# RG-LRU gate stage: when its weights are claimed and when its matmuls, activations and closing scan are issued relative to the projection chunks

A Trainium2 kernel in Tile, reviewed for correctness before it was run.

## The reference

~~~python
import math
import jax, jax.numpy as jnp
from jax import lax
import numpy as np
D_MODEL = 1024
BATCH = 1
SEQ = 1024
DEPTH = 1
DEC_BATCH = 8
DEC_SEQ = 4
PAST_LEN = 4096
PAGE_SIZE = 128
N_HEADS = 8
KV_HEADS = 2
GROUP = N_HEADS // KV_HEADS
HEAD_DIM = 64
Q_W = N_HEADS * HEAD_DIM
KV_W = KV_HEADS * HEAD_DIM
WINDOW = 128
REL_BUCKETS = 32
REL_MAX_DIST = 128
D_RNN = D_MODEL
RNN_BLOCKS = 16
RNN_BS = D_RNN // RNN_BLOCKS
CONV_W = 4
RG_C = 8.0
D_FF = 4 * D_MODEL
PLE_DIM = 256
EPS = 1e-6
NEG_INF = -1e30
IN_SIZES = (Q_W, KV_W, KV_W, D_RNN, D_RNN, D_MODEL, D_MODEL)
IN_COLS = sum(IN_SIZES)
IN_SPLITS = [int(s) for s in np.cumsum(IN_SIZES)[:-1]]
kernel_name = "hybrid_swa_sink_rglru_decode_step"
def rmsnorm(x, g):
    xf = x.astype(jnp.float32)
    y = xf * lax.rsqrt(jnp.mean(xf * xf, axis=-1, keepdims=True) + EPS) * g.astype(jnp.float32)
    return y.astype(x.dtype)
def rel_bucket(dist):
    n = jnp.maximum(dist, 0)
    max_exact = REL_BUCKETS // 2
    nf = jnp.maximum(n, 1).astype(jnp.float32)
    large = max_exact + (jnp.log(nf / max_exact) / math.log(REL_MAX_DIST / max_exact)
                         * (REL_BUCKETS - max_exact)).astype(jnp.int32)
    large = jnp.minimum(large, REL_BUCKETS - 1)
    return jnp.where(n < max_exact, n, large)
def window_attend(q, k, v, key_valid, sinks, rel_bias):
    B, N, Tq, H, Dh = q.shape
    Tk = k.shape[2]
    qg = q.reshape(B, N, Tq, KV_HEADS, GROUP, Dh)
    logits = jnp.einsum('bnqkgd,bnskd->bnkgqs', qg, k).astype(jnp.float32) * (Dh ** -0.5)
    dist = jnp.arange(Tq)[:, None] + (Tk - Tq) - jnp.arange(Tk)[None, :]
    bias = rel_bias[rel_bucket(dist)].astype(jnp.float32)
    bias = jnp.transpose(bias, (2, 0, 1)).reshape(KV_HEADS, GROUP, Tq, Tk)
    mask = (dist >= 0) & (dist <= WINDOW)
    mask = mask & key_valid[:, None, None, None, :]
    logits = jnp.where(mask, logits + bias, NEG_INF)
    sink = sinks.astype(jnp.float32).reshape(KV_HEADS, GROUP, 1, 1)
    m = jnp.maximum(jnp.max(logits, axis=-1, keepdims=True), sink)
    e = jnp.exp(logits - m)
    probs = e / (jnp.sum(e, axis=-1, keepdims=True) + jnp.exp(sink - m))
    out = jnp.einsum('bnkgqs,bnskd->bnqkgd', probs.astype(v.dtype), v)
    return out.reshape(B, N, Tq, H * Dh)
def causal_conv(x, prev, w, b):
    T = x.shape[1]
    xp = jnp.concatenate([prev.astype(x.dtype), x], axis=1)
    y = b + sum(w[j] * xp[:, j:j + T] for j in range(CONV_W))
    return y, xp[:, -(CONV_W - 1):]
def rglru(x, h0, wa, ba, wx, bx, lam):
    B, T, _ = x.shape
    xb = x.reshape(B, T, RNN_BLOCKS, RNN_BS)
    r = jax.nn.sigmoid((jnp.einsum('btnd,nde->btne', xb, wa).reshape(B, T, D_RNN) + ba).astype(jnp.float32))
    i = jax.nn.sigmoid((jnp.einsum('btnd,nde->btne', xb, wx).reshape(B, T, D_RNN) + bx).astype(jnp.float32))
    log_a = -RG_C * jax.nn.softplus(-lam.astype(jnp.float32)) * r
    a = jnp.exp(log_a)
    bterm = jnp.sqrt(-jnp.expm1(2.0 * log_a)) * (i * x.astype(jnp.float32))
    bterm = bterm.at[:, 0].add(a[:, 0] * h0.astype(jnp.float32))
    def combine(c1, c2):
        a1, b1 = c1
        a2, b2 = c2
        return a1 * a2, a2 * b1 + b2
    _, h = lax.associative_scan(combine, (a, bterm), axis=1)
    return h, h[:, -1]
def layer(x, p, k_past, v_past, conv_prev, h0, rel_bias, lw):
    B, T, _ = x.shape
    xn = rmsnorm(x, lw['norm1_g'])
    proj = xn @ lw['w_in']
    q, k, v, xr, gr, ga_logit, gr_logit = jnp.split(proj, IN_SPLITS, axis=-1)
    q = rmsnorm(q.reshape(B, T, N_HEADS, HEAD_DIM), lw['q_norm_g'])
    k = rmsnorm(k.reshape(B, T, KV_HEADS, HEAD_DIM), lw['k_norm_g'])
    v = v.reshape(B, T, KV_HEADS, HEAD_DIM)
    if k_past is None:
        nb = T // WINDOW
        qb = q.reshape(B, nb, WINDOW, N_HEADS, HEAD_DIM)
        kb = k.reshape(B, nb, WINDOW, KV_HEADS, HEAD_DIM)
        vb = v.reshape(B, nb, WINDOW, KV_HEADS, HEAD_DIM)
        kk = jnp.concatenate([jnp.concatenate([jnp.zeros_like(kb[:, :1]), kb[:, :-1]], axis=1), kb], axis=2)
        vv = jnp.concatenate([jnp.concatenate([jnp.zeros_like(vb[:, :1]), vb[:, :-1]], axis=1), vb], axis=2)
        key_valid = (jnp.arange(nb)[:, None] > 0) | (jnp.arange(2 * WINDOW)[None, :] >= WINDOW)
        att = window_attend(qb, kk, vv, key_valid, lw['sinks'], rel_bias).reshape(B, T, Q_W)
        k_all, v_all = k, v
        conv_prev = jnp.zeros((B, CONV_W - 1, D_RNN), x.dtype)
        h0 = jnp.zeros((B, D_RNN), jnp.float32)
    else:
        k_all = jnp.concatenate([k_past.astype(k.dtype), k], axis=1)
        v_all = jnp.concatenate([v_past.astype(v.dtype), v], axis=1)
        key_valid = jnp.ones((1, k_all.shape[1]), bool)
        att = window_attend(q[:, None], k_all[:, None], v_all[:, None], key_valid,
                            lw['sinks'], rel_bias)[:, 0]
    new_k = k_all[:, -WINDOW:]
    new_v = v_all[:, -WINDOW:]
    xc, new_conv = causal_conv(xr, conv_prev, lw['conv_w'], lw['conv_b'])
    h, h_last = rglru(xc, h0, lw['rg_wa'], lw['rg_ba'], lw['rg_wx'], lw['rg_bx'], lw['rg_lambda'])
    rnn = (h.astype(x.dtype) * jax.nn.gelu(gr)) @ lw['w_o_rnn']
    mix = (jax.nn.sigmoid(ga_logit) * (att @ lw['w_o_attn']) + jax.nn.sigmoid(gr_logit) * rnn) @ lw['w_out']
    x = x + mix
    hmid = jax.nn.relu(rmsnorm(x, lw['norm2_g']) @ lw['w_up'])
    x = x + (hmid * hmid) @ lw['w_down']
    gate = jax.nn.sigmoid(rmsnorm(x, lw['ple_norm_g']) @ lw['w_ple_gate'])
    x = x + gate * (p.astype(x.dtype) @ lw['w_ple'])
    return x, new_k, new_v, new_conv, h_last
def setup_inputs(seed: int = 0) -> dict:
    key = jax.random.key(seed)
    ks = jax.random.split(key, 32)
    f32 = jnp.float32
    def nrm(k, shape, scale=1.0):
        return jax.random.normal(k, shape, f32) * scale
    def gain(k, n):
        return 1.0 + 0.02 * jax.random.normal(k, (DEPTH, n), f32)
    u = jax.random.uniform(ks[20], (DEPTH, D_RNN), f32, minval=0.9, maxval=0.999)
    a0 = u ** (1.0 / RG_C)
    return {
        'x_prompt': nrm(ks[0], (BATCH, SEQ, D_MODEL)),
        'x_sample': nrm(ks[1], (DEC_BATCH, DEC_SEQ, D_MODEL)),
        'cache_k_win': nrm(ks[2], (DEPTH, DEC_BATCH, WINDOW, KV_HEADS, HEAD_DIM)),
        'cache_v_win': nrm(ks[3], (DEPTH, DEC_BATCH, WINDOW, KV_HEADS, HEAD_DIM)),
        'state_conv': nrm(ks[4], (DEPTH, DEC_BATCH, CONV_W - 1, D_RNN)),
        'state_h': nrm(ks[5], (DEPTH, DEC_BATCH, D_RNN), 0.5),
        'p_prompt': nrm(ks[6], (DEPTH, BATCH, SEQ, PLE_DIM)),
        'p_sample': nrm(ks[7], (DEPTH, DEC_BATCH, DEC_SEQ, PLE_DIM)),
        'rel_bias': nrm(ks[8], (REL_BUCKETS, N_HEADS), 0.2),
        'norm1_g': gain(ks[9], D_MODEL),
        'w_in': nrm(ks[10], (DEPTH, D_MODEL, IN_COLS), D_MODEL ** -0.5),
        'q_norm_g': gain(ks[11], HEAD_DIM),
        'k_norm_g': gain(ks[12], HEAD_DIM),
        'sinks': nrm(ks[13], (DEPTH, N_HEADS), 0.5),
        'w_o_attn': nrm(ks[14], (DEPTH, Q_W, D_MODEL), Q_W ** -0.5),
        'conv_w': nrm(ks[15], (DEPTH, CONV_W, D_RNN), CONV_W ** -0.5),
        'conv_b': nrm(ks[16], (DEPTH, D_RNN), 0.02),
        'rg_wa': nrm(ks[17], (DEPTH, RNN_BLOCKS, RNN_BS, RNN_BS), RNN_BS ** -0.5),
        'rg_ba': nrm(ks[18], (DEPTH, D_RNN), 0.02),
        'rg_wx': nrm(ks[19], (DEPTH, RNN_BLOCKS, RNN_BS, RNN_BS), RNN_BS ** -0.5),
        'rg_bx': nrm(ks[21], (DEPTH, D_RNN), 0.02),
        'rg_lambda': jnp.log(a0) - jnp.log1p(-a0),
        'w_o_rnn': nrm(ks[22], (DEPTH, D_RNN, D_MODEL), D_RNN ** -0.5),
        'w_out': nrm(ks[23], (DEPTH, D_MODEL, D_MODEL), D_MODEL ** -0.5),
        'norm2_g': gain(ks[24], D_MODEL),
        'w_up': nrm(ks[25], (DEPTH, D_MODEL, D_FF), D_MODEL ** -0.5),
        'w_down': nrm(ks[26], (DEPTH, D_FF, D_MODEL), D_FF ** -0.5),
        'ple_norm_g': gain(ks[27], D_MODEL),
        'w_ple_gate': nrm(ks[28], (DEPTH, D_MODEL, D_MODEL), D_MODEL ** -0.5),
        'w_ple': nrm(ks[29], (DEPTH, PLE_DIM, D_MODEL), PLE_DIM ** -0.5),
    }
def reference(x_prompt, x_sample, cache_k_win, cache_v_win, state_conv, state_h, p_prompt, p_sample,
              rel_bias, norm1_g, w_in, q_norm_g, k_norm_g, sinks, w_o_attn, conv_w, conv_b,
              rg_wa, rg_ba, rg_wx, rg_bx, rg_lambda, w_o_rnn, w_out, norm2_g, w_up, w_down,
              ple_norm_g, w_ple_gate, w_ple):
    xp, xs = x_prompt, x_sample
    kp_l, vp_l, cp_l, hp_l, ksl, vsl, csl, hsl = [], [], [], [], [], [], [], []
    for i in range(DEPTH):
        lw = dict(norm1_g=norm1_g[i], w_in=w_in[i], q_norm_g=q_norm_g[i], k_norm_g=k_norm_g[i],
                  sinks=sinks[i], w_o_attn=w_o_attn[i], conv_w=conv_w[i], conv_b=conv_b[i],
                  rg_wa=rg_wa[i], rg_ba=rg_ba[i], rg_wx=rg_wx[i], rg_bx=rg_bx[i],
                  rg_lambda=rg_lambda[i], w_o_rnn=w_o_rnn[i], w_out=w_out[i], norm2_g=norm2_g[i],
                  w_up=w_up[i], w_down=w_down[i], ple_norm_g=ple_norm_g[i],
                  w_ple_gate=w_ple_gate[i], w_ple=w_ple[i])
        xp, kp, vp, cp, hp = layer(xp, p_prompt[i], None, None, None, None, rel_bias, lw)
        xs, kss, vss, css, hss = layer(xs, p_sample[i], cache_k_win[i], cache_v_win[i],
                                       state_conv[i], state_h[i], rel_bias, lw)
        kp_l.append(kp); vp_l.append(vp); cp_l.append(cp); hp_l.append(hp)
        ksl.append(kss); vsl.append(vss); csl.append(css); hsl.append(hss)
    return (xp, xs,
            jnp.stack(kp_l), jnp.stack(vp_l), jnp.stack(cp_l), jnp.stack(hp_l),
            jnp.stack(ksl), jnp.stack(vsl), jnp.stack(csl), jnp.stack(hsl))
_drawn_inputs = setup_inputs
def setup_inputs(seed=0):
    import zlib
    import numpy as np
    out = dict(_drawn_inputs(seed))
    spreads = {}
    factors = {'rel_bias': 4.062,
     'norm1_g': 2.838,
     'q_norm_g': 8.0,
     'k_norm_g': 3.1,
     'sinks': 54.423,
     'rg_ba': 8.0,
     'rg_bx': 8.0,
     'norm2_g': 3.349,
     'ple_norm_g': 64.0}
    for name, (base, spread) in spreads.items():
        noise = np.random.default_rng([zlib.crc32(name.encode()), seed]).standard_normal(out[name].shape)
        drawn = base * np.exp(spread * noise) if base else spread * noise
        out[name] = __import__('jax').numpy.asarray(drawn.astype(out[name].dtype))
    for name, factor in factors.items():
        out[name] = (out[name] * factor).astype(out[name].dtype)
    return out
~~~

## The kernel before

This version passed the check below.

Parts that the change does not touch are left out, as marked.

~~~python
import heapq
import math
from collections import deque
from contextlib import ExitStack
from itertools import chain
import numpy as np
import concourse.bass as bass
import concourse.tile as tile
from concourse import mybir
from concourse._compat import with_exitstack
F32 = mybir.dt.float32
F32R = mybir.dt.float32r
AF = mybir.ActivationFunctionType
ALU = mybir.AluOpType
P = 128
D = 1024
KT = D // P
NP = 1024
NB, NT = 8, 4
NS = NB * NT
T = NP + NS
CW = T // 3
CH = [(c * CW, CW) for c in range(3)]
TH, CQ = T // 2, T // 4
H, G, HD, WIN = 8, 2, 64, 128
QW, KVW = 512, 128
FF = 4096
PLE = 256
EPS = 1e-6
NEG = -1e30
UL = 384
OFF_K, OFF_V = QW, QW + KVW
OFF_XR = QW + 2 * KVW
OFF_GR, OFF_GA, OFF_GRL = OFF_XR + D, OFF_XR + 2 * D, OFF_XR + 3 * D
# ... lines 35 to 49 left out
class Flow:
    def __init__(self):
        self.now, self.count, self.queue = 0, 0, []
    def later(self, chunks, fn):
        heapq.heappush(self.queue, (self.now + chunks, self.count, fn))
        self.count += 1
    def run(self, steps, chunks=0):
        def resume():
            wait = next(steps, None)
            if wait is not None:
                self.later(wait, resume)
        self.later(chunks, resume)
    def step(self):
        self.now += 1
# ... lines 64 to 69 left out
def trunk(ctx: ExitStack, tc: tile.TileContext, I, O):
    nc = tc.nc
    PE, ACT, DVE, POOL, SP = nc.tensor, nc.scalar, nc.vector, nc.gpsimd, nc.sync
# ... lines 73 to 76 left out
    pool = lambda name, bufs=1, **kw: ctx.enter_context(tc.tile_pool(name=name, bufs=bufs, **kw))
# ... lines 78 to 81 left out
    first_ab, first_ce, early = (tc.tile_pool(name=n, bufs=1, side=s) for n, s in
# ... lines 83 to 86 left out
    class big:
        @staticmethod
        def tile(shape, dtype, tag, name):
            return homes[tag[0]].tile(shape, dtype, tag=tag, name=name)
    spill = pool("spill", space=bass.MemoryType.DRAM)
    single = ExitStack()
    pm = single.enter_context(tc.tile_pool(name="pm", bufs=4, space=bass.MemoryType.PSUM))
    po = single.enter_context(tc.tile_pool(name="po", bufs=4, space=bass.MemoryType.PSUM))
    def main_bank():
        return pm.tile([P, 512], F32, tag="m", name="m")
    def bank():
        return po.tile([P, 512], F32, tag="o", name="o")
    def chunk_tmp(tag):
        return late.tile([P, TH], F32, tag=tag, name=tag, bufs=2)
    coming, raws, ready = deque(), deque(), deque()
    def fetch():
        if coming:
            load, split = coming.popleft()
            raws.append((load(), split))
    def divide():
        if raws:
            raw, split = raws.popleft()
            ready.append(split(raw))
            fetch()
    def weights():
        divide()
        return ready.popleft()
    def split_w(raw, nk, low=DVE, high=ACT.copy):
        hi = wpool.tile([P, KT, P], F32R, tag="wh", name="wh")
        lo = wpool.tile([P, KT, P], F32R, tag="wl", name="wl")
# ... lines 117 to 119 left out
    def raw_tile():
        return wpool.tile([P, KT, P], F32, tag="wraw", name="wraw")
    def use_w(w, c0, nk=KT, r0=0, low=DVE, high=ACT.copy):
        def load():
            raw = raw_tile()
            SP.dma_start(raw[:, :nk, :], w[r0:r0 + nk * P, c0:c0 + P].rearrange("(k p) c -> p k c", p=P))
            return raw
        coming.append((load, lambda raw: split_w(raw, nk, low, high)))
    def use_w_q(w, j):
        def load():
# ... lines 130 to 133 left out
            return raw
        coming.append((load, lambda raw: split_w(raw, KT)))
    def use_w_att(w, c0):
        def load():
# ... lines 138 to 141 left out
            return raw
        coming.append((load, lambda raw: split_w(raw, 4)))
    def use_w_rg(j):
        def load():
# ... lines 146 to 152 left out
        def split(wr):
            rg = big.tile([P, 4, P], F32R, tag="d5", name="rg")
# ... lines 155 to 159 left out
    GA_ORDER = (5, 0, 6, 4, 1, 2, 3, 7)
# ... lines 161 to 184 left out
    def piece(w, xk, nk, c, epilogue, banks=main_bank):
        wh, wl = w
        t0, n = CH[c]
        ps = banks()[:, :n]
        product(ps, lambda k: (wh[:, k, :], wl[:, k, :]),
                lambda k: tuple(a[:, t0:t0 + n] for a in xk(k)), nk)
        epilogue(c, t0, n, ps)
    def linear(xk, nk, epilogue):
# ... lines 193 to 205 left out
    ident = const.tile([P, P], F32, name="ident")
    blk = const1.tile([P, P], F32R, name="blk")
# ... lines 208 to 210 left out
    xa = big.tile([P, KT, T], F32R, tag="a", name="xa")
    xb = big.tile([P, KT, T], F32R, tag="b", name="xb")
    g1 = big.tile([P, T], F32, tag="e5", name="g1")
# ... lines 214 to 217 left out
    cx = [big.tile([P, 4, T], F32, tag=f"c{i}", name=f"cx{i}") for i in range(2)]
    xin = [cx[1][:, t, :D] for t in range(4)]
    xin += [big.tile([P, T], F32, tag=f"e{t}", name="xt")[:, :D] for t in range(3)]
    xin += [cx[0][:, t, :D] for t in range(2)]
    squares = cx[0][:, 3, :D]
    xns = list(xin)
    xns[2] = cx[0][:, 2, :D]
    def load_x(t):
        t0, n = tiles[t]
        SP.dma_start(xin[t][:n], rows(xp, xs, t0, n))
    sums, root, tmp = (const1.tile([P, 9], F32, name=n) for n in ("sums", "root", "tmp"))
# ... lines 229 to 263 left out
    hg = const.tile([P, 2], F32, name="hg")
    qg, kg = hg[:, 0:1], hg[:, 1:2]
    sink = const.tile([P, H], F32, name="sink")
    vec = const.tile([P, 80], F32, name="vec")
    vec_at = {"g2": 0, "g3": 8, "cw": 16, "cb": 48, "ba": 56, "bx": 64, "lam": 72}
    def load_vectors():
        SP.dma_start(sink, I["sinks"][0].partition_broadcast(P))
        SP.dma_start(smask, I["c_smask"])
        vrow = const1.tile([P, P], F32, name="vrow")
# ... lines 273 to 281 left out
    qh = big.tile([P, 4, T], F32R, tag="c0", name="qh")
    ql = big.tile([P, 4, T], F32R, tag="c1", name="ql")
    kh = [big.tile([P, T], F32R, tag=f"d{g}", name=f"kh{g}") for g in range(G)]
    kl = [big.tile([P, T], F32R, tag=f"d{2 + g}", name=f"kl{g}") for g in range(G)]
    knew = const1.tile([P, NS], F32, name="knew")
    qnew = const1.tile([P, 4, NS], F32, name="qnew")
    vnew = const1.tile([NS, P], F32, name="vnew")
    def project_normalised(tag, gain, dest):
        raw = big.tile([P, T], F32, tag=tag, name="raw")
        def epilogue(c, t0, n, ps):
            i = project_normalised.count
            project_normalised.count += 1
            f = big.tile([P, 3, CW], F32, tag=("d6", "d7", "e4", "e5")[i % 2 if i < 4 else (i - 2) % 4], name="hn")
            parts = big.tile([P, 2, CW], F32R, tag=SQUARE_TAGS[i], name="parts")
# ... lines 296 to 316 left out
    SQUARE_TAGS = ("e3", "e7", "e3") + ("e0", "e1") * 4 + ("e0", "e7", "e2", "e7")
    def halves(g):
        return slice(g * HD, (g + 1) * HD), slice((1 - g) * HD, (2 - g) * HD)
    def put_k(c, t0, n, kn):
# ... lines 321 to 327 left out
        if c == 2:
            DVE.tensor_copy(knew, kn[:, n - NS:])
            flow.later(2, lambda: window_out(kn[:, n - NS - WIN:n - NS], knew, "k"))
    def window_out(last, new, which):
        ps = bank()
        PE.transpose(ps[:, :P], last, ident)
        PE.transpose(ps[:NS, P:2 * P], new, ident)
        w = const1.tile([P, 2, P], F32, tag="win", name="win", bufs=2)
# ... lines 336 to 343 left out
    s_dram = spill.tile([KT, P, T], F32, name="s_dram")
    def gate_r(j):
        st = stream.tile([P, T], F32, tag="st", name="sgr")
        linear(xnk, KT,
               lambda c, t0, n, ps: ACT.copy(st[:, t0:t0 + n], ps))
        SP.dma_start(s_dram[j], st)
    def put_q(j):
# ... lines 351 to 359 left out
    relb = const1.tile([64, H], F32, name="relb")
    POOL.memset(relb, 0.0)
    POOL.memset(relb[32:33, :], NEG)
    sel = stream.tile([64, UL], F32, tag="st", name="sel")
    by_dist = big.tile([H, UL], F32, tag="d4", name="by_dist")
    rev = spill.tile([H, P * UL], F32, name="rev")
    NK = WIN + NS
    smask = const1.tile([P, NS], F32, name="smask")
    sb = const1.tile([P, G, NK], F32, name="sb")
    sk = const1.tile([P, G], F32, name="sk")
# ... lines 370 to 377 left out
    def biases():
        for g in range(G):
            b = big.tile([P, 4, 2 * WIN], F32, tag=f"e{g}", name=f"bias{g}")
# ... lines 381 to 383 left out
        few = stream.tile([NT * 4, G, WIN + NT + 1], F32, tag="st", name="few")
# ... lines 385 to 388 left out
        each = stream.tile([NT * 4, NB, NT * 4], F32, tag="st", name="each")
# ... lines 390 to 399 left out
    vt = stream.tile([P, T], F32, tag="st", name="vt")
# ... lines 401 to 416 left out
    put_kraw = project_normalised("e6", kg, put_k)
    put_v = lambda c, t0, n, ps: ACT.copy(vt[:, t0:t0 + n], ps)
    held = []
    hold = lambda *a: held.append(a)
    def release(put):
        put(*held.pop(0))
# ... lines 423 to 432 left out
    roots(3, 6)
    w_k = ready.popleft()
    piece(w_k, xnk, KT, 0, hold)
    scaled(3)
    divide()
    w_v = ready.popleft()
    turned(3)
    POOL.tensor_scalar(qg, qg, -0.5 * HD ** -0.5, None, op0=ALU.mult)
# ... lines 441 to 473 left out
    vs = [big.tile([P, 8, P], F32R, tag=f"d{4 + g}", name="vs") for g in range(G)]
# ... lines 475 to 492 left out
    def attend():
        def logits(g, b):
# ... lines 495 to 498 left out
            m, nm, den, es = (const1.tile([P, 4], F32, tag=f"{n}{g}", name=n, bufs=2) for n in ("mx", "nm", "den", "es"))
            S = big.tile([P, 4, 2 * WIN], F32, tag=f"e{2 + g}", name="S")
# ... lines 501 to 521 left out
        def turn(g, b, S):
            ph = big.tile([P, 2, 512], F32R, tag=f"e{4 + 2 * g}", name="ph")
            pl = big.tile([P, 2, 512], F32R, tag=f"e{5 + 2 * g}", name="pl")
# ... lines 525 to 546 left out
        sums = big.tile([P, 4 * WIN], F32, tag="d7", name="sums")
        S = [None] * G
# ... lines 549 to 565 left out
    def attend_samples():
        ck = big.tile([P, NB, P], F32, tag="e7", name="ck")
        cv = big.tile([P, NB, P], F32, tag="e6", name="cv")
        SP.dma_start(ck, I["cache_k_win"][0].rearrange("s w g d -> w s (g d)"))
        SP.dma_start(cv, I["cache_v_win"][0].rearrange("s w g d -> w s (g d)"))
        e4 = big.tile([P, T], F32, tag="e4", name="e4")
        S = e4[:, :G * NK].rearrange("p (g k) -> p g k", g=G)
# ... lines 573 to 576 left out
        for g in range(G):
            go = slice(g * HD, (g + 1) * HD)
            z = big.tile([P, D], F32, tag=f"e{2 + g}", name="qz")
# ... lines 580 to 583 left out
            step = P + NT * 4
            for s in range(NB):
                POOL.tensor_copy(z[go, s * step:s * step + NT * 4].rearrange("p (t j) -> p t j", t=NT), src[:, s])
            qz.append(z)
        yield 2
        kt = big.tile([P, NB, P], F32, tag="e5", name="kt")
        for h in range(2):
            ps = bank()
            for s in range(4):
                PE.transpose(ps[:, s * P:(s + 1) * P], ck[:, 4 * h + s, :], ident)
            ACT.copy(kt[:, 4 * h:4 * h + 4, :], ps.rearrange("p (s w) -> p s w", s=4))
        yield 1
        m, nm, den, es = (const1.tile([P, G], F32, tag="s" + n, name=n) for n in ("mx", "nm", "den", "es"))
        for g in range(G):
            c = slice(g, g + 1)
            ps = bank()
            for s in range(NB):
                PE.matmul(ps[:, :WIN], qz[g][:, s * P:(s + 1) * P], kt[:, s, :], start=s == 0, stop=s == NB - 1)
            PE.matmul(ps[:, WIN:NK], qa[g], knew, start=True, stop=True)
            DVE.tensor_tensor_reduce(S[:, g, :], ps[:, :NK], sb[:, g, :], 1.0, sk[:, c],
                                     op0=ALU.add, op1=ALU.max, accum_out=m[:, c])
            DVE.tensor_scalar(nm[:, c], m[:, c], -1.0, None, op0=ALU.mult)
            ACT.activation(S[:, g, :], S[:, g, :], AF.Exp, bias=nm[:, c], accum_out=den[:, c])
            ACT.activation(es[:, c], sk[:, c], AF.Exp, bias=nm[:, c])
            DVE.tensor_tensor(den[:, c], den[:, c], es[:, c], op=ALU.add)
            DVE.reciprocal(den[:, c], den[:, c])
            DVE.tensor_scalar(S[:, g, :], S[:, g, :], den[:, c], None, op0=ALU.mult)
            yield 1 + g
        ps = bank()
        for g in range(G):
            PE.transpose(ps[:, g * P:(g + 1) * P], S[:, g, :WIN], ident)
            PE.transpose(ps[:NS, (2 + g) * P:(3 + g) * P], S[:, g, WIN:], ident)
        DVE.tensor_copy(pt, ps[:, :2 * P].rearrange("p (g k) -> p g k", g=G))
        DVE.tensor_copy(ptn[:NS], ps[:NS, 2 * P:].rearrange("p (g k) -> p g k", g=G))
        yield 1
        ps = bank()
        PE.matmul(ps[:, :2 * P], vnew, ptn[:NS], start=True, stop=True)
        pv = ps[:, 2 * P:].rearrange("p (g k) -> p g k", g=G)
        for s in range(NB):
            if s == NB // 2:
                yield 1
            PE.matmul(pv[:, :, s * 16:(s + 1) * 16], cv[:, s, :], pt[:, :, s * 16:(s + 1) * 16], start=True, stop=True)
        yield 1
        for g in range(G):
            go = slice(g * HD, (g + 1) * HD)
            at = ats[g]
            DVE.tensor_copy(at[go], ps[go, g * P:(g + 1) * P])
            DVE.tensor_tensor(at[go], at[go], pv[go, g], op=ALU.add)
        for g in range(G):
            go = slice(g * HD, (g + 1) * HD)
            at = ats[g]
            av = at[go].rearrange("p (s t j) -> p s t j", s=NB, t=NT)
            hv = qh[go, :, NP:].rearrange("p j (s t) -> p s t j", t=NT)
            lv = ql[go, :, NP:].rearrange("p j (s t) -> p s t j", t=NT)
            for j in range(4):
                ACT.copy(hv[:, :, :, j], av[:, :, :, j])
                DVE.tensor_tensor(lv[:, :, :, j], av[:, :, :, j], f32(hv[:, :, :, j]), op=ALU.subtract)
    lam = col("lam", 0, KT)
    lt = const1.tile([P, 5, KT], F32, name="lt")
    la, ls, lz, lz2, lp = (lt[:, i, :] for i in range(5))
    nc8, nc16, pc8 = (const1.tile([P, KT], F32, name=n) for n in ("nc8", "nc16", "pc8"))
    def decay():
        DVE.tensor_scalar(la, lam, -1.0, None, op0=ALU.mult)
        DVE.tensor_tensor(ls, la, lam, op=ALU.max)
        ACT.activation(ls, ls, AF.Sigmoid, scale=-1.0)
        POOL.tensor_scalar(lz, ls, -1.0, 2.0, op0=ALU.mult, op1=ALU.add)
        yield 1
        DVE.reciprocal(lz, lz)
        POOL.tensor_tensor(lz, lz, ls, op=ALU.mult)
        POOL.tensor_tensor(lz2, lz, lz, op=ALU.mult)
        POOL.tensor_scalar(lp, lz2, 1.0 / 17, 1.0 / 15, op0=ALU.mult, op1=ALU.add)
        for d in (13, 11, 9, 7, 5, 3, 1):
            POOL.tensor_tensor(lp, lp, lz2, op=ALU.mult)
            POOL.tensor_scalar(lp, lp, 1.0 / d, None, op0=ALU.add)
            if d in (11, 5):
                yield 1
        POOL.tensor_tensor(lp, lp, lz, op=ALU.mult)
        DVE.tensor_scalar(la, la, 0.0, 8.0, op0=ALU.max, op1=ALU.mult)
        POOL.tensor_scalar(lp, lp, 16.0, None, op0=ALU.mult)
        POOL.tensor_tensor(pc8, lp, la, op=ALU.add)
        POOL.tensor_scalar(nc8, pc8, -1.0, None, op0=ALU.mult)
        POOL.tensor_scalar(nc16, pc8, -2.0, None, op0=ALU.mult)
    flow.run(decay(), 24)
    srow = stream.tile([P, T], F32, tag="st", name="srow")
    SP.dma_start(srow[:24, :D], I["state_conv"][0].rearrange("s w d -> (s w) d"))
    SP.dma_start(srow[24:32, :D], I["state_h"][0])
    state = const1.tile([P, KT, 36], F32, name="state")
    def turn_state():
        ps = bank()
        for j in range(KT):
            PE.transpose(ps[:, j * 32:(j + 1) * 32], srow[:32, j * P:(j + 1) * P], ident[:32, :32])
        DVE.tensor_copy(state[:, :, :32], ps[:, :KT * 32].rearrange("p (j s) -> p j s", j=KT))
    flow.later(2, turn_state)
    flow.run(chain(attend(), attend_samples()), 2)
    for j in range(KT):
        gate_r(j)
    rnn, scans, scan_of = [], deque(), deque()
    def recur(j):
        xr = big.tile([P, T], F32, tag="d6", name="xr")
        xsp = const1.tile([P, NB, 7], F32, tag="xsp", name="xsp", bufs=2)
        POOL.memset(xr[:, 0:3], 0.0)
        def put_xr(c, t0, n, ps):
            if c < 2:
                ACT.copy(xr[:, 3 + t0:3 + t0 + n], ps)
            else:
                ACT.copy(xr[:, 3 + t0:3 + NP], ps[:, :n - NS])
                ACT.copy(xsp[:, :, 3:], ps[:, n - NS:].rearrange("p (s t) -> p s t", t=NT))
        POOL.tensor_copy(xsp[:, :, 0:3], state[:, j, :24].rearrange("p (s w) -> p s w", w=3))
        linear(xnk, KT, put_xr)
        xc = big.tile([P, T], F32, tag="d0", name="xc")
        xcs = xc[:, NP:].rearrange("p (s t) -> p s t", t=NT)
        cw = lambda i: col("cw", i * KT + j)
        ACT.activation(xc[:, :NP], xr[:, 3:3 + NP], AF.Identity, scale=cw(3), bias=col("cb", j))
        ACT.activation(xcs, xsp[:, :, 3:7], AF.Identity, scale=cw(3), bias=col("cb", j))
        for i in range(3):
            DVE.scalar_tensor_tensor(xc[:, :NP], xr[:, i:i + NP], cw(i), xc[:, :NP], op0=ALU.mult, op1=ALU.add)
            DVE.scalar_tensor_tensor(xcs, xsp[:, :, i:i + NT], cw(i), xcs, op0=ALU.mult, op1=ALU.add)
        POOL.tensor_copy(state[:, j, 32:35], xr[:, NP:NP + 3])
        POOL.tensor_copy(state[:, j, 0:24].rearrange("p (s w) -> p s w", w=3), xsp[:, :, 4:7])
        gl = big.tile([P, T], F32, tag=f"e{j}", name="gl")
        def gates():
            xhl = [big.tile([P, T], F32R, tag=f"d{1 + 2 * b}", name="xhl") for b in range(2)]
            for b, low in enumerate((POOL, DVE)):
                o, other = halves(b)
                ACT.copy(xhl[b][o], xc[o])
                low.tensor_tensor(xhl[b][other], xc[o], f32(xhl[b][o]), op=ALU.subtract)
            for _ in before or ():
                pass
            yield 1
            divide()
            yield 1
            wh, wl = ready.popleft()
            rt = big.tile([P, T], F32, tag="d2", name="rt")
            it = big.tile([P, T], F32, tag="d4", name="it")
            for c, (t0, n) in enumerate(CH):
                t = slice(t0, t0 + n)
                for b in range(2):
                    o, other = halves(b)
                    ps = bank()[:, :n]
                    PE.matmul(ps, wh[:, b, :], xhl[b][:, t], start=True, stop=False)
                    PE.matmul(ps, wl[:, b, :], xhl[b][:, t], start=False, stop=True)
                    ACT.activation(rt[o, t], ps[o], AF.Sigmoid, bias=col("ba", j)[o])
                    ACT.activation(it[o, t], ps[other], AF.Sigmoid, bias=col("bx", j)[o])
                if c == 1:
                    yield 1
            a = big.tile([P, T], F32, tag="d7", name="a")
            a2 = big.tile([P, T], F32, tag="d1", name="a2")
            ACT.activation(a2, rt, AF.Exp, scale=nc16[:, j:j + 1])
            ACT.activation(a, rt, AF.Exp, scale=nc8[:, j:j + 1])
            ACT.activation(rt, rt, AF.Tanh, scale=pc8[:, j:j + 1])
            POOL.tensor_tensor(it, it, xc, op=ALU.mult)
            yield 1
            DVE.scalar_tensor_tensor(rt, a2, 1.0, rt, op0=ALU.add, op1=ALU.mult)
            scans.append((a, rt, it))
        def scan():
            a, th, it = scans.popleft()
            ACT.activation(th, th, AF.Sqrt)
            DVE.tensor_tensor(th, th, it, op=ALU.mult)
            a0 = a[:, NP:].rearrange("p (s t) -> p s t", t=NT)[:, :, 0]
            b0 = th[:, NP:].rearrange("p (s t) -> p s t", t=NT)[:, :, 0]
            ah = const1.tile([P, NB], F32, tag="ah", name="ah")
            DVE.tensor_tensor(ah, a0, state[:, j, 24:32], op=ALU.mult)
            DVE.tensor_tensor(b0, b0, ah, op=ALU.add)
            DVE.memset(a0, 0.0)
            DVE.tensor_tensor_scan(a, a, th, 0.0, op0=ALU.mult, op1=ALU.add)
            yield
            POOL.tensor_copy(state[:, j, 35:36], a[:, NP - 1:NP])
            POOL.tensor_copy(state[:, j, 24:32], a[:, NP:].rearrange("p (s t) -> p s t", t=NT)[:, :, NT - 1])
            POOL.tensor_tensor(gl, a, gl, op=ALU.mult)
            rnn.append(gl)
        before = None
        if j:
            before = scan_of.popleft()()
            next(before)
        scan_of.append(scan)
        flow.run(gates(), 1)
        linear(xnk, KT,
               lambda c, t0, n, ps: ACT.activation(gl[:, t0:t0 + n], ps, AF.Gelu_apprx_tanh))
    for j in range(KT):
        recur(j)
    flow.later(3, lambda: list(scan_of.popleft()()))
    A = [None] * KT
    for j in GA_ORDER:
        A[j] = big.tile([P, T], F32, tag=f"d{j}", name="A")
        linear(xnk, KT,
               lambda c, t0, n, ps: ACT.activation(A[j][:, t0:t0 + n], ps, AF.Sigmoid))
    ra = big.tile([P, KT, T], F32R, tag="a", name="ra")
    rb_ = big.tile([P, KT, T], F32R, tag="b", name="rb_")
    for j in range(KT):
        linear(lambda k: (qh[:, k, :], ql[:, k, :]), 4,
               lambda c, t0, n, ps: DVE.tensor_tensor(A[j][:, t0:t0 + n], A[j][:, t0:t0 + n], ps, op=ALU.mult))
        ACT.copy(ra[:, j, :], rnn[j])
        DVE.tensor_tensor(rb_[:, j, :], rnn[j], f32(ra[:, j, :]), op=ALU.subtract)
    def last_rows():
        crow = stream.tile([P, T], F32, tag="st", name="crow")
        for h in range(2):
            ps = bank()
            for j in range(4):
                PE.transpose(ps[:36, j * P:(j + 1) * P], state[:, 4 * h + j, :], ident)
            DVE.tensor_copy(crow[:36, h * 512:(h + 1) * 512], ps[:36, :])
        SP.dma_start(O["conv_prompt"][0, 0], crow[32:35, :D])
        SP.dma_start(O["conv_sample"][0].rearrange("s w d -> (s w) d"), crow[0:24, :D])
        SP.dma_start(O["h_prompt"][0], crow[35:36, :D])
        SP.dma_start(O["h_sample"][0], crow[24:32, :D])
    last_rows()
    X = [None] * KT
    def residual(j):
        X[j] = big.tile([P, T], F32, tag=f"d{j}", name="X")
        xi = stream.tile([P, 8, P], F32, tag="st", name="xi")
        xj = const.tile([NS, P], F32, tag="xj", name="xj")
        SP.dma_start(xi, xp[:, j * P:(j + 1) * P].rearrange("(t p) d -> p t d", p=P))
        SP.dma_start(xj, xs[:, j * P:(j + 1) * P])
        yield 2
        for h in range(2):
            ps = bank()
            for t in range(4):
                PE.transpose(ps[:, t * P:(t + 1) * P], xi[:, 4 * h + t, :], ident)
            ACT.copy(X[j][:, h * 512:(h + 1) * 512], ps)
        ps = bank()
        PE.transpose(ps[:, :NS], xj, ident[:NS, :NS])
        ACT.copy(X[j][:, NP:], ps[:, :NS])
    mh = [big.tile([P, 4, T], F32R, tag=f"c{i}", name=f"mh{i}") for i in range(2)]
    ml = [None] * KT
    for j in range(KT):
        st = stream.tile([P, T], F32, tag="st", name="sin")
        SP.dma_start(st, s_dram[j])
        ACT.activation(st, st, AF.Sigmoid)
        ml[j] = big.tile([P, T], F32R, tag=f"e{j}", name="ml")
        def put_mix(c, t0, n, ps):
            o = slice(t0, t0 + n)
            DVE.tensor_tensor(st[:, o], st[:, o], ps, op=ALU.mult)
            POOL.tensor_tensor(st[:, o], st[:, o], A[j][:, o], op=ALU.add)
            hi = mh[j // 4][:, j % 4, o]
            ACT.copy(hi, st[:, o])
            DVE.tensor_tensor(ml[j][:, o], st[:, o], f32(hi), op=ALU.subtract)
        if j == KT - 1:
            first = residual(0)
            next(first)
            flow.run(first, 3)
        linear(lambda k: (ra[:, k, :], rb_[:, k, :]), KT, put_mix)
    early.__exit__(None, None, None)
    first_ab.__exit__(None, None, None)
    left = ctx.enter_context(tc.tile_pool(name="left", bufs=1, side="left", reuse_waits="tile"))
    late = ctx.enter_context(tc.tile_pool(name="late", bufs=1, side="left", reuse_waits="tile"))
    ones = late.tile([P, P], F32, name="ones")
    POOL.memset(ones, 1.0)
    ssq = late.tile([P, T], F32, name="ssq")
    HALF = [slice(0, TH), slice(TH, T)]
    def hidden_rows(j2, th_, dtype, name):
        return left.tile([P, 2, TH], dtype, tag=f"h{j2}{th_}", name=name)
    pp, psm = I["p_prompt"][0, 0], I["p_sample"][0].rearrange("b t d -> (b t) d")
    ph = [hidden_rows(k, 0, F32R, "ph").rearrange("p h n -> p (h n)") for k in range(2)]
    pl = [hidden_rows(2 + k, 0, F32R, "pl").rearrange("p h n -> p (h n)") for k in range(2)]
    wple = [left.tile([P, 2, D], F32R, tag=f"ring{2 + i}", name="wple") for i in range(2)]
    def embedding():
        praw = [left.tile([P, 4, PLE], F32, tag=f"ring{h}", name="praw") for h in range(2)]
        prow = hidden_rows(0, 1, F32, "prow")[:NS, 0, :PLE]
        wraw = [hidden_rows(2 + k, 1, F32, "wraw").rearrange("p h n -> p (h n)")[:, :D] for k in range(2)]
        SP.dma_start(prow, psm)
        for h in range(2):
            SP.dma_start(praw[h], pp[h * 512:(h + 1) * 512].rearrange("(t p) d -> p t d", p=P))
        for k in range(2):
            SP.dma_start(wraw[k], I["w_ple"][0, k * P:(k + 1) * P, :])
        yield 3
        def split(k, o, ps):
            ACT.copy(ph[k][:, o], ps)
            DVE.tensor_tensor(pl[k][:, o], ps, f32(ph[k][:, o]), op=ALU.subtract)
        ps = bank()
        for k in range(2):
            PE.transpose(ps[:, k * NS:(k + 1) * NS], prow[:, k * P:(k + 1) * P], ident[:NS, :NS])
        for k in range(2):
            split(k, slice(NP, T), ps[:, k * NS:(k + 1) * NS])
        yield 1
        for h in range(2):
            for k in range(2):
                ps = bank()
                for t in range(4):
                    PE.transpose(ps[:, t * P:(t + 1) * P], praw[h][:, t, k * P:(k + 1) * P], ident)
                split(k, slice(h * 512, (h + 1) * 512), ps)
                yield 2
        for k in range(2):
            ACT.copy(wple[0][:, k, :], wraw[k])
            DVE.tensor_tensor(wple[1][:, k, :], wraw[k], f32(wple[0][:, k, :]), op=ALU.subtract)
            yield 1
    for j in range(KT):
        if j < KT - 1:
            flow.run(residual(j + 1))
        def put_x1(c, t0, n, ps):
            o = slice(t0, t0 + n)
            x = X[j][:, o]
            DVE.tensor_tensor(x, x, ps, op=ALU.add)
            if j == 0:
                POOL.tensor_tensor(ssq[:, o], x, x, op=ALU.mult)
            else:
                sq = chunk_tmp("t")
                POOL.tensor_tensor(sq[:, :n], x, x, op=ALU.mult)
                POOL.tensor_tensor(ssq[:, o], ssq[:, o], sq[:, :n], op=ALU.add)
        if j == 1:
            flow.run(embedding(), 1)
        linear(lambda k: (mh[k // 4][:, k % 4, :], ml[k]), KT, put_x1)
    first_ce.__exit__(None, None, None)
    right = ctx.enter_context(tc.tile_pool(name="right", bufs=1, side="right", reuse_waits="tile"))
    phases = [(kind, f) for f in range(FF // D) for kind in ("up", "down")]
    place, blocks = {}, {}
    def load_block(ph_, name):
        kind, f = phases[ph_]
        mh_, kh_ = int(name[1]) - 1, int(name[2]) - 1
        i = {"A12": 0, "A11": 1, "A21": 2, "A22": 3}[name]
        if ph_:
            i = place[ph_ - 1, {"A12": "A21", "A11": "A22", "A21": "A11", "A22": "A12"}[name]]
        t = right.tile([P, 4, 512], F32, tag=f"w{i}", name="wblock")
# ... lines 895 to 905 left out
    xn = [[right.tile([P, 2, TH], F32, tag=f"e{j2}{h}", name="xn") for h in range(2)] for j2 in range(4)]
    g2h = late.tile([P, KT], F32, name="g2h")
    DVE.tensor_scalar(g2h, col("g2", 0, KT), -0.5, None, op0=ALU.mult)
    hid = None
    ring = [left.tile([P, 2, 2, TH], F32R, tag=f"ring{i}", name=f"ring{i}") for i in range(2)]
    s2 = None
    xc_dram = spill.tile([28, P, 2, TH], F32, name="xc_dram")
    PRODUCTS = [("A12", "B21"), ("A11", "B11"), ("S2", "T2"), ("S3", "T3"), ("A22", "T4"), ("S1", "T1"), ("S4", "B22")]
    W_HOME = {"A12": "A12", "A11": "A11", "S3": "A21", "A22": "A22", "S1": "A11"}
    B_HOME = {"B21": (1, 0), "B11": (0, 0), "T2": (0, 0), "T3": (0, 1), "T4": (1, 0), "T1": (0, 0), "B22": (1, 1)}
    NPH = len(phases)
    STEPS = 28 * NPH
# ... lines 918 to 925 left out
    def w_sums(u):
        ph_, q, p2 = u // 28, u % 28 // 4, u % 4 // 2
        eng = POOL if phases[ph_][0] == "down" or ph_ == 0 else DVE
        v = lambda n: w_view(ph_, n, p2)
        if q == 1:
            eng.tensor_tensor(v("A21"), v("A11"), v("A21"), op=ALU.subtract)
# ... lines 932 to 937 left out
    def w_high(u):
        ph_, q, p2 = u // 28, u % 28 // 4, u % 4 // 2
        tag = ("wh", "wl", "wraw")[u // 2 % 3]
        units[u] = [wpool.tile([P, 4, 2 * P], F32R, tag=tag, name=n) for n in ("wuh", "wul")]
# ... lines 942 to 977 left out
    def x2_parts(j, th_):
        m, p2 = j // 4, j % 4 // 2
        if (m, p2, th_) not in x2:
            row, half = {(0, 0): (p2, 1), (1, 0): (2 + p2, 0), (1, 1): (p2, 0), (0, 1): (2 + p2, 1)}[m, th_]
            x2[m, p2, th_] = (hidden_rows(row, half, F32R, "x2h"),
                              right.tile([P, 2, TH], F32R, tag=f"e{2 * m + p2}{th_}", name="x2l"))
# ... lines 984 to 998 left out
    def evacuate(u, ps):
# ... lines 1000 to 1005 left out
        q11, q12, q21, q22 = (quarter(m, th_) for m in range(2) for th_ in range(2))
        put = lambda to, of, op: DVE.tensor_tensor(to, of, ps, op=op)
        if kind == "up":
            if q == 0:
# ... lines 1010 to 1016 left out
            if h is not None:
                def squared_relu():
                    ACT.activation(h, h, AF.Relu)
                    ACT.activation(h, h, AF.Square)
                flow.later(1, squared_relu)
            return
        last = ph_ == NPH - 1
# ... lines 1024 to 1027 left out
        if last:
            if q == 1:
                flow.later(8, lambda: third_gain(p, 0))
            elif q == 4:
                DVE.tensor_tensor(q21, q21, q22, op=ALU.add)
                flow.later(5, lambda: third_gain(p + 4, 0))
    def differences(p):
        x12, x21, x22 = X[p][:, HALF[1]], X[p + 4][:, HALF[0]], X[p + 4][:, HALF[1]]
        for x in (x12, x21):
            POOL.tensor_tensor(x, x, x22, op=ALU.subtract)
    B_AT = {0: 0, 1: 1}
    SUMS_AT = {3: 0, 0: 1}
    gw, raw_gate = {}, {}
    def load_gate(j):
        if j < 4:
            raw = right.tile([P, 2, TH], F32, tag=f"e{j}1", name="graw").rearrange("p h n -> p (h n)")
            raw_gate[j] = raw[:, :D].rearrange("p (k c) -> p k c", k=KT)
        else:
            raw_gate[j] = wpool.tile([P, KT, P], F32, tag="wl", name="graw")
        SP.dma_start(raw_gate[j], I["w_ple_gate"][0, :, j * P:(j + 1) * P].rearrange("(k p) c -> p k c", p=P))
    def split_gate(j):
        if j < 4:
            i = place[NPH - 1, ("A21", "A22", "A11", "A12")[j]]
            w = right.tile([P, 2, KT, P], F32R, tag=f"w{i}", name="gw")
        else:
            w = left.tile([P, 2, KT, P], F32R, tag=f"ring{j - 4}", name="gw")
# ... lines 1054 to 1077 left out
    def second_norm():
# ... lines 1079 to 1081 left out
        r, u = (stream.tile([P, T], F32, tag="st", name=n) for n in ("rms", "u"))
# ... lines 1083 to 1110 left out
    e_dram = spill.tile([KT, P, T], F32, name="e_dram")
    flow.run(second_norm(), 1)
    flow.step()
    for j in range(KT):
        j2, h2 = ((2, 1), (3, 1), (0, 1), (1, 1))[j % 4]
        e = hidden_rows(j2, h2, F32, "e")
        for h in range(2):
            for c in range(2):
                o = slice(HALF[h].start + c * CQ, HALF[h].start + (c + 1) * CQ)
                ps = main_bank()[:, :CQ]
                product(ps, lambda k: tuple(w[:, k, j * P:(j + 1) * P] for w in wple), lambda k: (ph[k][:, o], pl[k][:, o]), 2)
                ACT.copy(e[:, h, c * CQ:(c + 1) * CQ], ps)
                if (j, h) != (KT - 1, 1):
# ... lines 1124 to 1127 left out
    acc = ctx.enter_context(tc.tile_pool(name="acc", bufs=4, space=bass.MemoryType.PSUM, reuse_waits="tile"))
    hid = [[hidden_rows(j2, h, F32, "hid") for h in range(2)] for j2 in range(4)]
    ring += [left.tile([P, 2, 2, TH], F32R, tag=f"ring{i}", name=f"ring{i}") for i in (2, 3)]
    s2 = [stream.tile([P, 4, 2 * P], F32, tag="st", name="s2") for _ in range(2)]
# ... lines 1132 to 1134 left out
    for s in range(STEPS):
# ... lines 1136 to 1141 left out
        a = acc.tile([P, 2, 512], F32, tag="acc", name="acc")
# ... lines 1143 to 1151 left out
        while pending:
            evacuate(*pending.popleft())
        pending.append((s, a[:, :, :CQ]))
        prepare_b(s)
# ... lines 1156 to 1164 left out
    while pending:
        evacuate(*pending.popleft())
    rms = {}
    yp, ys = O["y_prompt"][0], O["y_sample"].rearrange("b t d -> (b t) d")
    def third_norm(th_):
        o = HALF[th_]
        a = acc.tile([P, 2, 512], F32, tag="acc", name="acc")
# ... lines 1172 to 1176 left out
        rms[th_] = wpool.tile([P, TH], F32, tag="wraw", name="rms3")
        rsqrt(rms[th_], ssq2[:, o], chunk_tmp("t"))
    def write_out(j, parts):
        for tt in parts:
            yo = wpool.tile([P, len(tt), P], F32, tag="wl", name="yo")
            ps = acc.tile([P, 2, 512], F32, tag="acc", name="acc")[:, 0, :]
# ... lines 1183 to 1188 left out
    def gate_out(j, th_, gt, e, a, cs):
        o = slice(HALF[th_].start + cs[0] * CQ, HALF[th_].start + (cs[-1] + 1) * CQ)
        og = slice(cs[0] * CQ, (cs[-1] + 1) * CQ)
        n = len(cs)
        v = lambda t: t.rearrange("p (c n) -> p c n", c=n)
        DVE.tensor_tensor(v(gt[:, og]), a[:, cs[0]:cs[-1] + 1, :CQ], v(rms[th_][:, og]), op=ALU.mult)
        ACT.activation(gt[:, og], gt[:, og], AF.Sigmoid, scale=-0.5)
# ... lines 1196 to 1198 left out
    def second_half(n):
        for _ in range(n):
            j = rest.popleft()
            if j < 4:
                x12, x22 = X[j][:, HALF[1]], X[j + 4][:, HALF[1]]
                DVE.tensor_tensor(x12, x12, x22, op=ALU.add)
            third_gain(j, 1)
    for th_ in range(2):
        for j in range(KT):
            e = wpool.tile([P, TH], F32, tag="wh", name="e")
            SP.dma_start(e, e_dram[j, :, HALF[th_]])
            gt = stream.tile([P, TH], F32, tag="st", name="gt")
            a = acc.tile([P, 2, 512], F32, tag="acc", name="acc")
# ... lines 1212 to 1225 left out
            if not last:
                gate_out(j, th_, gt, e, a, [0, 1])
                flow.later(2, lambda j=j, t=((0, 1, 2, 3), (4, 5, 6, 7))[th_]: write_out(j, [t, (8,)][:th_ + 1]))
            if th_ == 0:
                if j < 2:
# ... lines 1231 to 1238 left out
_INS = ["x_prompt", "x_sample", "cache_k_win", "cache_v_win", "state_conv", "state_h", "p_prompt", "p_sample",
# ... lines 1240 to 1242 left out
_OUTS = [("y_prompt", (1, 1024, 1024)), ("y_sample", (8, 4, 1024)),
# ... lines 1244 to 1247 left out
def kernel(**inputs):
# ... lines 1249 to 1258 left out
    for name, a in given.items():
        arrays[f"in_{name}"] = a
        I[name] = nc.dram_tensor(f"in_{name}", a.shape, mybir.dt.from_np(a.dtype), kind="ExternalInput").ap()
    for name, shape in _OUTS:
        O[name] = nc.dram_tensor(f"out_{name}", shape, F32, kind="ExternalOutput").ap()
# ... lines 1264 to 1268 left out
~~~

## The change

The gate work of each recurrent block is a generator interleaved with the projection chunks by `flow`. This version claims the split gate weights directly after `divide()` and then waits two chunks, so the gate matmuls are issued one chunk later. That gives the `xhl` splits more time to finish before TensorE needs them. The closing scan of the last block moves from three chunks to four, so that it still follows the gate stage that feeds it.

~~~diff
--- before.py
+++ after.py
@@ -710,10 +710,10 @@
             for _ in before or ():
                 pass
             yield 1
             divide()
-            yield 1
             wh, wl = ready.popleft()
+            yield 2
             rt = big.tile([P, T], F32, tag="d2", name="rt")
             it = big.tile([P, T], F32, tag="d4", name="it")
             for c, (t0, n) in enumerate(CH):
                 t = slice(t0, t0 + n)
@@ -760,9 +760,9 @@
         linear(xnk, KT,
                lambda c, t0, n, ps: ACT.activation(gl[:, t0:t0 + n], ps, AF.Gelu_apprx_tanh))
     for j in range(KT):
         recur(j)
-    flow.later(3, lambda: list(scan_of.popleft()()))
+    flow.later(4, lambda: list(scan_of.popleft()()))
     A = [None] * KT
     for j in GA_ORDER:
         A[j] = big.tile([P, T], F32, tag=f"d{j}", name="A")
         linear(xnk, KT,
~~~

## The check

The check is the build for the chip, then a run in the instruction-level simulator with its race detector on. The run must end, and the outputs must be finite and agree with the reference within bounds. The ways it can end:

A. it passes
B. a data race: two accesses to the same memory (SBUF, PSUM or DRAM) that nothing orders, a PSUM bank conflict among them
C. a semaphore race: a wait that different increments can meet, or an increment or clear that is not ordered with a wait and can change what the wait sees
D. deadlock or hang: instructions wait on each other for ever, whether the build finds the cycle, the simulator stops, or the run times out
E. NaN or inf turns up in an output or on the way
F. wrong values: finite, but they differ from the reference by more than the check allows
G. a read of memory that was never written or still holds another tile's data, or an access out of bounds
H. the build refuses the kernel: no space, an operand or instruction that the hardware rules do not allow, or a check of the builder such as low-precision accumulation
I. the chip stops the program with an error

## The review, before the run

Let n be `flow.now` when `flow.run(gates(), 1)` is called in `recur(j)`. The body of `linear` is left out; three steps per call is assumed, one per entry of `CH`. The old version already needed at least that: its hand-over came at n+5, before the next `next(before)` two linears later.

**Hand-over through `scans` (a host-side deque).**
- Before: xhl at n+1, `divide()` at n+2, pop and chunks 0-1 at n+3, chunk 2 at n+4, append at n+5.
- After: n+1, `divide()` and pop at n+2, chunks 0-1 at n+4, chunk 2 at n+5, append at n+6.
- The consumer, `next(before)` in `recur(j+1)`, runs after the three gr steps and three xr steps, when `now` is n+6. The step that reaches n+6 has already run the generator, so the deque holds its entry. The margin is now zero, but the order holds.
- For j = 7 the gr linear ends at n+3. `flow.later(3, ...)` would tie at n+6 with a smaller `count` and pop an empty deque. `flow.later(4, ...)` lands at n+7, after the append.

**Order of weights in `ready`.** `divide()` stays at n+2. The pop moves from n+3 to n+2, both inside the gr linear. The next `weights()` call comes only when the xr or GA linear starts, so no other pop lies between and `rg` is still at the front. The preceding `divide()` leaves at least one entry.

**Slots, over one period of six chunks.**
- d0 `xc`: last read by `POOL.tensor_tensor(it, it, xc, ...)` at n+5. The next `xc` is written after the n+6 step. Safe.
- d1: `xhl[0]` is last read by chunk 2 at n+5, then `a2` is written. `a2` is last read by the `scalar_tensor_tensor` at n+6. The next `xhl` comes at n+7. Safe.
- d3 `xhl[1]`: last read at n+5, next written at n+7. Safe.
- d2 and d4 (`rt`, `it`): read by the scan at n+6, replaced at n+10. Safe.
- d7 `a`: last read when `before` is drained at n+7, replaced at n+11. Safe.
- d5 `rg`: last matmul at n+5. With one split ahead, the next `rg` is split when the following gr linear starts, at n+6. Safe.
- d6 `xr`: the delayed gate part does not touch it.

**The tail deserves the least trust.** `GA_ORDER` begins with 5, so `A[5]` takes d5 from the last `rg`. With steps after each piece, `A[5]` chunk 0 is traced before any of the last gate matmuls, and chunk 1 before the final ones. In the old version only the chunk-2 gate matmuls followed that write in the code.

The release of `rg` depends on all its readers, so the Sigmoid that first writes `A[5]` must wait for them. A deadlock would need those matmuls to depend on `A[5]`, and they do not:
- They read `xhl` and `rg`, write `po` banks, and are drained by ACT into `rt` and `it`. Those slots were freed by block 6's scan.
- `A[5]` holds at most three of four `pm` banks, while the gates use the separate `po` pool.

Other ready work can be scheduled past the waiting Sigmoid. This costs time, not progress.

The other tail tags are clear. `A[0]` is first written after n+6, and `xc` is last read at n+5. `A[4]`, `A[1]`, `A[2]` and `A[7]` come several linears after the closing scan at n+7.

**PSUM.** Each gate product is a `start=True`/`stop=True` pair in its own bank from `bank()`. Chunks 0 and 1 use four banks, exactly the pool, and each is drained by two activations. The flags and bank count do not change. Tile supplies the semaphores from the traced accesses, and no manual synchronisation is touched.

**Uninitialised reads and numerics.** All three chunks still fill `rt` and `it` before the Exp and Tanh passes. The arithmetic, dtypes and shapes are identical. `rnn[7]` is appended at n+7, well before the `ra`/`rb_` loop. `last_rows()` still follows the final state copies.

Chances: A 91%, B 1%, C 1%, D 3%, E 0.5%, F 1%, G 1%, H 1%, I 0.5%.

Forecast: A.

## The result

The version deadlocked.

~~~text
DeadlockException: Deadlock detected!
Tile wraw_4978 (needed by I-4979, InstDMACopy from kernel.py::125) is waiting for a slot of tag 'wraw' (without tag= or offset=, a tile's tag is its name) of pool 'weights' (bufs=2); all of that tag's slots are held by wraw_4821, wraw_4854.
Tile A_4849 (needed by I-4881, InstActivation from kernel.py::769) is waiting for a slot of tag 'd5' of pool 'kept' (bufs=1); all of that tag's slots are held by rg_4751.
Tile o_4930 (needed by I-4931, InstMatmult from kernel.py::723) is waiting for a slot of tag 'o' (without tag= or offset=, a tile's tag is its name) of pool 'po' (bufs=4); all of that tag's slots are held by o_4884, o_4889, o_4894, o_4899.
If the tiles on a line above must be live at the same time, raise bufs= for their tag or give some of them another tag.
  line 1264, in kernel: with _tile.TileContext(nc) as tc:
~~~

## The repair

A later version passed the same check. Against the failing version:

~~~diff
--- before.py
+++ after.py
@@ -697,28 +697,31 @@
         ACT.activation(xcs, xsp[:, :, 3:7], AF.Identity, scale=cw(3), bias=col("cb", j))
         for i in range(3):
             DVE.scalar_tensor_tensor(xc[:, :NP], xr[:, i:i + NP], cw(i), xc[:, :NP], op0=ALU.mult, op1=ALU.add)
             DVE.scalar_tensor_tensor(xcs, xsp[:, :, i:i + NT], cw(i), xcs, op0=ALU.mult, op1=ALU.add)
         POOL.tensor_copy(state[:, j, 32:35], xr[:, NP:NP + 3])
         POOL.tensor_copy(state[:, j, 0:24].rearrange("p (s w) -> p s w", w=3), xsp[:, :, 4:7])
         gl = big.tile([P, T], F32, tag=f"e{j}", name="gl")
         def gates():
             xhl = [big.tile([P, T], F32R, tag=f"d{1 + 2 * b}", name="xhl") for b in range(2)]
-            for b, low in enumerate((POOL, DVE)):
+            for b in range(2):
                 o, other = halves(b)
                 ACT.copy(xhl[b][o], xc[o])
-                low.tensor_tensor(xhl[b][other], xc[o], f32(xhl[b][o]), op=ALU.subtract)
+            for t in (slice(0, 2 * CW), slice(2 * CW, T)):
+                for b in range(2):
+                    o, other = halves(b)
+                    DVE.tensor_tensor(xhl[b][other, t], xc[o, t], f32(xhl[b][o, t]), op=ALU.subtract)
             for _ in before or ():
                 pass
             yield 1
             divide()
+            yield 1
             wh, wl = ready.popleft()
-            yield 2
             rt = big.tile([P, T], F32, tag="d2", name="rt")
             it = big.tile([P, T], F32, tag="d4", name="it")
             for c, (t0, n) in enumerate(CH):
                 t = slice(t0, t0 + n)
                 for b in range(2):
                     o, other = halves(b)
                     ps = bank()[:, :n]
                     PE.matmul(ps, wh[:, b, :], xhl[b][:, t], start=True, stop=False)
                     PE.matmul(ps, wl[:, b, :], xhl[b][:, t], start=False, stop=True)
@@ -755,19 +758,19 @@
         if j:
             before = scan_of.popleft()()
             next(before)
         scan_of.append(scan)
         flow.run(gates(), 1)
         linear(xnk, KT,
                lambda c, t0, n, ps: ACT.activation(gl[:, t0:t0 + n], ps, AF.Gelu_apprx_tanh))
     for j in range(KT):
         recur(j)
-    flow.later(4, lambda: list(scan_of.popleft()()))
+    flow.later(3, lambda: list(scan_of.popleft()()))
     A = [None] * KT
     for j in GA_ORDER:
         A[j] = big.tile([P, T], F32, tag=f"d{j}", name="A")
         linear(xnk, KT,
                lambda c, t0, n, ps: ACT.activation(A[j][:, t0:t0 + n], ps, AF.Sigmoid))
     ra = big.tile([P, KT, T], F32R, tag="a", name="ra")
     rb_ = big.tile([P, KT, T], F32R, tag="b", name="rb_")
     for j in range(KT):
         linear(lambda k: (qh[:, k, :], ql[:, k, :]), 4,
~~~

## Which parts matter

Each of these was run through the same check:

- only the part of the repair at lines 706 to 709 (from `for b, low in enumerate((POOL, DVE)):`) of the failing version: deadlocked, as before
- only the part of the repair at lines 714 to 715 (from `wh, wl = ready.popleft()`) of the failing version: passed the check
- only the part of the repair at lines 764 to 764 (from `flow.later(4, lambda: list(scan_of.popleft()()))`) of the failing version: was refused by the build ("IndexError: pop from an empty deque /   line 196, in linear: flow.step() /   line 65, in step: heapq.heappop(self.queue)[2]()")

## Why

The fault is the pair `wh, wl = ready.popleft()` / `yield 2` in `gates()`. It moves the gate matmuls of chunks 0 and 1 one projection chunk later. In the last block, j = 7, that puts them behind the first write of `A[5]`.

Let n be `flow.now` at `flow.run(gates(), 1)` in `recur(7)`. The gr `linear` ends at n+3, and the GA loop starts with `A[5]`, which shares tag `d5` with `rg`. Before the change, chunks 0 and 1 were issued at n+3, ahead of `A[5]`. After it they are issued at n+4, after the first `A[5]` piece.

The tool's numbers agree. One `linear` piece takes 26 numbers: one bank, 24 matmuls and one activation. The order in the code is:

- `A_4849` is created. Its weight split and fetch include `wraw_4854`.
- I-4881 is the Sigmoid of `A[5]`, chunk 0, and the first write of that tile.
- `o_4884`, `o_4889`, `o_4894` and `o_4899` follow, five numbers each (bank, two matmuls, two activations). These are gate chunks 0 and 1.
- Numbers 4904 to 4929 are `A[5]`, chunk 1.
- `o_4930` and I-4931 begin gate chunk 2, which still reads `rg_4751`.

The cycle follows.

- I-4881, on ScalarE, waits for `rg_4751`. That tile was created earlier, but its last readers are the chunk-2 matmuls, which come later.
- I-4931 needs a fifth `po` bank, and the pool has four. All four are held by the earlier gate products.
- Those banks are freed by the `rt` and `it` activations. They also run on ScalarE and come after I-4881 in the code.

ScalarE stands at I-4881, so the banks never drain, chunk 2 never runs and `rg` is never released.

The version before the change also wrote `A[5]` ahead of the chunk-2 matmuls, yet it passed. There the drains of all four banks preceded the Sigmoid, and chunk 2 needs only two banks. TensorE could finish with `rg` while ScalarE waited.

The `wraw` line looks like a consequence. By the same count I-4979 is the fetch traced when the `linear` of `A[0]` starts. The default split in `split_w` uses `ACT.copy`, so a split that would free an older raw tile can queue behind the stuck Sigmoid. The queue depth and engines for these weights are in left-out lines, so this is not settled.

The repair at lines 714 to 715 restores `yield 1` before the pop, and that part alone passed. It is a cure: the drains of chunks 0 and 1 again precede the Sigmoid, so the cycle does not exist.

Neither of the other parts passed alone. The new `xhl` loop at lines 706 to 709, alone, deadlocked as before. Changing `flow.later(4, ...)` to 3, alone, was refused with `IndexError: pop from an empty deque`. The likely reason is a tie at n+6: the closing scan, queued earlier, runs before the append to `scans`. With the old gate timing the full repair uses 3, and 4 works too, since the run of lines 714 to 715 kept it.

Two things stay open. The report does not say why the scheduler did not move the gate activations past I-4881. Its three lines, one stuck instruction each on SP, ScalarE and TensorE, fit in-order issue per engine. Whether the early pop alone, with the old total delay, would pass is also open (not run).

## On a chip

The builder stopped this version before a program existed, so nothing reached the chip. The Trainium skill ("TensorE: Matmul & The Clock Gate") says ScalarE's queue is strict FIFO, so a program with this ScalarE order and Tile's waits would hang there. With the gate activations placed ahead of the Sigmoid, the shown dependencies form no cycle.

## The review in hindsight

The review found the right place. It saw that "`A[5]` chunk 0 is traced before any of the last gate matmuls", and that formerly "only the chunk-2 gate matmuls followed that write".

The step that went wrong is "A deadlock would need those matmuls to depend on `A[5]`, and they do not", together with "Other ready work can be scheduled past the waiting Sigmoid." It looked for a dependency through data, through the `rt` and `it` slots and through the `pm` pool, but not through ScalarE's order. It took for granted that ScalarE would pass the stalled Sigmoid; that ready work may be reordered is no promise that it will be.

The facts that close the cycle stood in the review: the banks "are drained by ACT", and "Chunks 0 and 1 use four banks, exactly the pool". They were not joined. The code issues six gate banks from a pool with `bufs=4`, and all the drains are `ACT.activation` calls traced after another `ACT.activation` that needs `rg` released. Counting that the last reader of `rg` needs more than the pool's four banks, with ScalarE taken in order, would have shown it.

The hand-over timing was right. The forecast of an empty deque with `flow.later(3, ...)` fits the `IndexError` in the partial run.

## What to carry to other kernels

When a change delays work in an interleaved schedule, check the seam where the next phase takes over a single-slot tag. If a write that waits for a slot comes earlier in the code, assume its engine stalls there, and ask whether the holder's last readers can finish without anything behind it on that engine. Count banks as well as data: here two banks still needed after the stalled write passed, while six from a pool of four deadlocked.
